# A change to a kernel

A Trainium2 kernel in raw Bass. Each change is traced through the code before it is run; then its result is given, and at the end why.

## The inputs

From the reference program:

~~~python
D_MODEL = 1024
BATCH = 1
SEQ = 512
DEPTH = 1
HGRN_HEADS = 4
HGRN_HEAD_DIM = 128
HGRN_WIDTH = HGRN_HEADS * HGRN_HEAD_DIM
HGRN_CHUNK = 64
FOX_HEADS = 8
FOX_HEAD_DIM = 64
FOX_WIDTH = FOX_HEADS * FOX_HEAD_DIM
FOX_QBLOCK = 128
PEER_HEADS = 8
PEER_DK = 256
PEER_DK_HALF = PEER_DK // 2
N_KEYS = 128
N_EXPERTS = N_KEYS * N_KEYS
PEER_TOPK = 16
PEER_CHUNK = 128
RMS_EPS = 1e-6
_IN_SIZES = (HGRN_WIDTH, HGRN_WIDTH, HGRN_WIDTH, HGRN_WIDTH,
             FOX_WIDTH, FOX_WIDTH, FOX_WIDTH, FOX_HEADS,
             D_MODEL, D_MODEL)
IN_WIDTH = sum(_IN_SIZES)
IN_SPLITS = tuple(int(v) for v in np.cumsum(_IN_SIZES)[:-1])
kernel_name = "hgrn2_fox_gated_peer_block"
_drawn_inputs = setup_inputs
def setup_inputs(seed: int = 0) -> dict:
    key = jax.random.key(seed)
    ks = jax.random.split(key, 16)
    f32 = jnp.float32
    nrm = lambda k, shape, s: jax.random.normal(k, shape, f32) * s
    return {
        "x": nrm(ks[0], (BATCH, SEQ, D_MODEL), 1.0),
        "norm_mix_w": 1.0 + nrm(ks[1], (DEPTH, D_MODEL), 0.02),
        "w_in": nrm(ks[2], (DEPTH, D_MODEL, IN_WIDTH), D_MODEL ** -0.5),
        "hgrn_lb_logits": nrm(ks[3], (DEPTH + 1, HGRN_WIDTH), 0.5),
        "hgrn_norm_w": 1.0 + nrm(ks[4], (DEPTH, HGRN_WIDTH), 0.02),
        "fox_f_bias": 2.0 + nrm(ks[5], (DEPTH, FOX_HEADS), 0.5),
        "w_branch_hgrn": nrm(ks[6], (DEPTH, HGRN_WIDTH, D_MODEL), HGRN_WIDTH ** -0.5),
        "w_branch_fox": nrm(ks[7], (DEPTH, FOX_WIDTH, D_MODEL), FOX_WIDTH ** -0.5),
        "w_out": nrm(ks[8], (DEPTH, D_MODEL, D_MODEL), D_MODEL ** -0.5),
        "norm_ffn_w": 1.0 + nrm(ks[9], (DEPTH, D_MODEL), 0.02),
        "peer_w_q": nrm(ks[10], (DEPTH, D_MODEL, PEER_HEADS * PEER_DK), D_MODEL ** -0.5),
        "peer_sub_keys": nrm(ks[11], (DEPTH, PEER_HEADS, 2, N_KEYS, PEER_DK_HALF), PEER_DK_HALF ** -0.5),
        "peer_u": nrm(ks[12], (DEPTH, N_EXPERTS, D_MODEL), D_MODEL ** -0.5),
        "peer_v": nrm(ks[13], (DEPTH, N_EXPERTS, D_MODEL), 0.5),
        "norm_final_w": 1.0 + nrm(ks[14], (D_MODEL,), 0.02),
    }
def setup_inputs(seed=0):
    import zlib
    import numpy as np
    out = dict(_drawn_inputs(seed))
    spreads = {}
    factors = {'hgrn_norm_w': 3.012, 'norm_final_w': 2.874}
    for name, (base, spread) in spreads.items():
        noise = np.random.default_rng([zlib.crc32(name.encode()), seed]).standard_normal(out[name].shape)
        drawn = base * np.exp(spread * noise) if base else spread * noise
        out[name] = __import__('jax').numpy.asarray(drawn.astype(out[name].dtype))
    for name, factor in factors.items():
        out[name] = (out[name] * factor).astype(out[name].dtype)
    return out
~~~

## The kernel

This version passes the check below. Parts that the changes do not touch are left out, as marked.

~~~python
import concourse.bass as bass
from concourse import mybir
from contextlib import ExitStack
F32 = mybir.dt.float32
F32R = mybir.dt.float32r
BF16 = mybir.dt.bfloat16
U32 = mybir.dt.uint32
ALU = mybir.AluOpType
ACT = mybir.ActivationFunctionType
AX = mybir.AxisListType
P = 128
D = 1024
T = 512
KD = D // P
NT = T // P
# ... lines 16 to 18 left out
PH = 8
NK = 128
NC = NK
TOPK = 16
EPS = 1e-6
W = KD * P
LOWEST = -3.0e38
RAW, SPL, RING = 4, 8, 4
LEAD = 4
# ... lines 28 to 42 left out
WO0 = BR0 + KD
WQ0 = WO0 + KD
NQ = PH * 2
U0 = WQ0 + NQ
V0 = U0 + NC
# ... lines 48 to 50 left out
EV_OFFX, EV_OFFY, EV_DIAG, EV_OUT, EV = 2, 3, 9, 10, 11
# ... lines 52 to 64 left out
TB = 32
QUAD = 4
TS = 3
DT = T - P
S0 = TS * P
# ... lines 70 to 76 stand in the diff
LAST = 2
KEPT = 8
# ... lines 79 to 102 left out
def build(nc, xT, w_in, w_ff, c_head, norm_mix, lb_logits, hgrn_norm, fox_bias, w_a, w_b, w_out, norm_ffn, w_q, keys,
          u_t, u_rows, v_tab, norm_final, c_f32, c_mask, c_iota, y):
# ... lines 105 to 111 stand in the diff
    def sem(name):
        return outer.enter_context(nc.semaphore(name))
    with outer:
        raw = sb(outer, "raw", [P, RAW, W])
# ... lines 116 to 121 left out
        bank = [outer.enter_context(nc.psum_tensor(f"bank{i}", [P, T], F32)) for i in range(6)]
# ... lines 123 to 126 left out
        def spl(n, part, cols):
            s = spl_slot(n)
            return spl_a[:, part, s, cols] if s < RING else spl_b[:, part, s - RING, cols]
# ... lines 130 to 135 stand in the diff
            if n < BR0:
                return w_in[:, COLS[n]:COLS[n] + P].rearrange("(k p) c -> p k c", p=P)
            if n < WO0:
# ... lines 139 to 145 left out
            if n < V0:
                return u_t[n - U0, :, :]
# ... lines 148 to 154 stand in the diff
                dst = raw[:, s, :].rearrange("p (k c) -> p k c", k=KD)
                sp.dma_start(dst[:, 0:4, :], w_a[:, c:c + P].rearrange("(k p) c -> p k c", p=P)) \
# ... lines 157 to 162 left out
            else:
                sp.dma_start(raw[:, s, :], unit_source(n)).then_inc(unit_loaded[s], 16)
# ... lines 165 to 168 left out
        def split_hi(eng, n):
            s = n % RAW
            eng.wait_ge(unit_loaded[s], 16 * loads_before(n, s))
            if spl_before(n) is not None:
                eng.wait_ge(unit_used, last_step(spl_before(n)) + 1)
            eng.activation(spl(n, 0, slice(0, W)), raw[:, s, :], ACT.Copy).then_inc(hi_done, 1)
        def split_lo(eng, n):
            eng.wait_ge(hi_done, n + 1)
            eng.tensor_tensor(spl(n, 1, slice(0, W)), raw[:, n % RAW, :],
                              spl(n, 0, slice(0, W)).bitcast(F32), ALU.subtract).then_inc(lo_done, 1)
# ... lines 179 to 190 left out
        ctx = ExitStack()
        with ctx:
# ... lines 193 to 282 left out
            def gpsimd_mixers(pool):
# ... lines 284 to 287 left out
                pool.wait_ge(lo_done, 2)
# ... lines 289 to 300 left out
                for n in range(N_IN):
                    split_lo(pool, n + LEAD)
                    if n == FF0 + 1:
# ... lines 304 to 307 left out
                        pool.tensor_tensor(ff[:, 1, :], ff[:, 1, :], negc[:, :], ALU.add).then_inc(ff_abs, 1)
# ... lines 309 to 312 left out
                    if n == FF0 + 5:
                        pool.wait_ge(lo_done, n + LEAD + 1)
# ... lines 315 to 366 left out
            def hgrn_exp(act_e, e):
                if e >= EV * HH:
                    return
                h, kind = divmod(e, EV)
# ... lines 371 to 390 left out
            def scalar_mixers(act_e):
# ... lines 392 to 395 left out
                for k in range(KD):
# ... lines 397 to 399 left out
                    if k == 1:
# ... lines 401 to 404 left out
                        act_e.activation(spl(0, 0, half_cols[1]), raw[:, 0, half_cols[1]], ACT.Copy) \
                            .then_inc(hi_done, 1)
# ... lines 407 to 420 left out
                for n in range(N_IN):
                    if n >= EARLY and unit_of_step(n) is not None:
                        split_hi(act_e, unit_of_step(n))
                    p, part = divmod(n - FX_STEP0, 3)
# ... lines 425 to 472 left out
            def vector_mixers(dve):
# ... lines 474 to 478 left out
                for k in range(KD):
# ... lines 480 to 483 left out
                    if k == 1:
                        dve.wait_ge(first_hi, 1)
                        dve.tensor_tensor(spl(0, 1, half_cols[0]), raw[:, 0, half_cols[0]],
                                          spl(0, 0, half_cols[0]).bitcast(F32), ALU.subtract).then_inc(first_lo, 1)
# ... lines 488 to 512 left out
                def pre1(e):
# ... lines 514 to 523 left out
                    dve.tensor_tensor(o[:, :, 0, :], mid, c[:, :, 0, :], ALU.subtract).then_inc(hg_diff, 1)
# ... lines 525 to 549 left out
                def post(e):
                    h, kind = divmod(e, EV)
# ... lines 552 to 583 left out
                for n in range(N_IN):
                    pr = pbank(n)
                    if n - 3 in ON_STEP:
                        h = ON_STEP.index(n - 3)
                        dve.wait_ge(on_mm, h + 1)
                        dve.tensor_scalar(cum[:, h, :], mean_bank(h), 1.0 / P, EPS,
                                          ALU.mult, ALU.add).then_inc(on_mean, 1)
# ... lines 591 to 598 left out
                    if n == N_IN - 1:
                        for k in range(KD):
                            dve.wait_ge(ab_hi, k + 1)
                            dve.tensor_tensor(abs_[:, 1, k, :], ab[:, k, :], abs_[:, 0, k, :].bitcast(F32),
                                              ALU.subtract).then_inc(ab_lo, 1)
# ... lines 604 to 629 left out
                    if HF0 < n <= HQ0:
                        f = n - 1
                        dve.wait_ge(f_sig, f + 1)
                        dve.tensor_scalar(cum[:, f, :], kk[:, f, :], lbt[:, 5, f:f + 1], lbt[:, 4, f:f + 1],
                                          ALU.mult, ALU.add).then_inc(f_ready, 1)
# ... lines 635 to 657 left out
                    if n == FF0 + 5:
                        dve.wait_ge(ff_log, 1)
                        dve.tensor_tensor_scan(negc[:, :], ff[:, 1, :], ff[:, 0, :], 0.0,
                                               ALU.mult, ALU.subtract).then_inc(ff_scan, 1)
# ... lines 662 to 666 left out
                    p, part = divmod(n - FX_STEP0, 3)
# ... lines 668 to 686 left out
            def tensor_mixers(pe):
                def project(n):
                    if n:
                        pe.wait_ge(lo_done, last_step(n) + 1)
# ... lines 691 to 693 left out
                    if HI0 <= n < FF0:
                        i, s0 = n % 4, (n & ~3) % SPL
                        t = slice(i * P, (i + 1) * P)
                        half = spl_a if s0 < RING else spl_b
# ... lines 698 to 701 left out
                    elif n == 0:
                        for k in range(KD):
# ... lines 704 to 706 left out
                            if k == 4:
                                pe.wait_ge(lo_done, 1)
# ... lines 709 to 720 left out
                def hgrn_mm(e):
                    h, kind = divmod(e, EV)
# ... lines 723 to 806 left out
                for n in range(N_IN):
# ... lines 808 to 820 left out
                    p, part = divmod(n - FX_STEP0, 3)
# ... lines 822 to 834 left out
        ctx = ExitStack()
        with ctx:
            abs_ = sb(ctx, "ab_split", [P, 2, KD, T], F32R)
            gate = sb(ctx, "gate", [P, 2, 2, T])
            part = sb(ctx, "part", [P, 2, T])
            mbuf = sb(ctx, "mbuf", [P, 2, T])
            xbuf = sb(ctx, "xbuf", [P, 2, T])
            sqb = sb(ctx, "sqb", [P, 2, T])
            nb = sb(ctx, "nb", [P, 2, T])
# ... lines 844 to 849 stand in the diff
            sg_ready, br_free, m_ready, m_hi, m_lo = (sem("sg_ready"), sem("br_free"), sem("m_ready"),
                                                      sem("m_hi"), sem("m_lo"))
            mchain = sem("mchain")
            h_ready, h_sq, h_sum, h_ms, h_mean, h_root = sem("h_ready"), sem("h_sq"), sem("h_sum"), sem("h_ms"), \
# ... lines 854 to 862 left out
            def sync_queries(sp):
                def gates(c):
# ... lines 865 to 875 left out
                for n in range(BR0, U0):
# ... lines 877 to 884 left out
                    if 0 <= c < KD - 2:
                        sp.wait_ge(h_ready, c + 1)
# ... lines 887 to 890 left out
                store_scores(sp, NQ - 2)
                store_scores(sp, NQ - 1)
# ... lines 893 to 898 stand in the diff
                    act_e.wait_ge(row_done, k + 1 if k < HH else HH)
                    if k >= HH:
                        act_e.wait_ge(fx_out, k - HH + 1)
                    act_e.activation(abs_[:, 0, k, :], ab[:, k, :], ACT.Copy).then_inc(ab_hi, 1)
                for n in range(BR0, U0):
# ... lines 904 to 911 left out
                    elif n < WQ0:
                        c = n - WO0
                        act_e.wait_ge(h_ready, c + 1)
# ... lines 915 to 921 left out
                        act_e.wait_ge(hw_ready, c + 1)
# ... lines 923 to 934 stand in the diff
                    dve.wait_ge(unit_used, BR0 + c + 1)
                    for b in range(2):
                        ins = dve.tensor_tensor(part[:, b, :], bank[2 * ((c + 1) % 2) + b][:, :], gate[:, c % 2, b, :],
# ... lines 938 to 943 left out
                    dve.tensor_tensor(act[:, 1, c, :], mbuf[:, c % 2, :], act[:, 0, c, :].bitcast(F32),
                                      ALU.subtract).then_inc(m_lo, 1)
                for c in range(KD):
                    dve.wait_ge(xres_in[c % 2], 16 * (c // 2 + 1))
                    dve.wait_ge(unit_used, WO0 + c + 1)
                    dve.tensor_tensor(ab[:, c, :], bank[4 + c % 2][:, :], xbuf[:, c % 2, :], ALU.add) \
                        .then_inc(h_ready, 1)
                    dve.wait_ge(h_ready, c + 1)
# ... lines 952 to 962 left out
                    dve.tensor_tensor(abs_[:, 1, c, :], mbuf[:, c % 2, :], abs_[:, 0, c, :].bitcast(F32),
                                      ALU.subtract).then_inc(hw_lo, 1)
                dve.wait_ge(h_ms, 1)
                dve.tensor_scalar(nb[:, 0, :], bank[6][:, :], 1.0 / D, EPS, ALU.mult, ALU.add).then_inc(h_mean, 1)
# ... lines 967 to 976 left out
                for j in range(NQ):
# ... lines 978 to 982 left out
                    if j < KD:
# ... lines 984 to 990 left out
                        dve.tensor_tensor(act[:, 1, j, :], mbuf[:, j % 2, :], act[:, 0, j, :].bitcast(F32),
                                          ALU.subtract).then_inc(x2_lo, 1)
# ... lines 993 to 995 left out
            def tensor_queries(pe):
                for c in range(KD):
                    n = BR0 + c
                    pe.wait_ge(lo_done, n + 1)
# ... lines 1000 to 1011 left out
                for c in range(KD):
                    n = WO0 + c
                    pe.wait_ge(lo_done, n + 1)
                    if c >= 2:
                        pe.wait_ge(h_ready, c - 1)
# ... lines 1017 to 1033 left out
                for j in range(NQ):
                    n = WQ0 + j
                    pe.wait_ge(lo_done, n + 1)
# ... lines 1037 to 1047 left out
                pe.wait_ge(lo_done, U0 + 1)
                pe.wait_ge(x2_lo, KD)
                pe.wait_ge(qt_ready, NQ - 1)
                unit_product(bank[0][:, 0:DT], U0, act, cols=slice(0, DT)).then_inc(unit_used, 1)
# ... lines 1052 to 1075 left out
        gates_in = mixbuf[:, 0:8 * DT].rearrange("p (s b c t) -> p s b c t", s=2, c=4, t=TB)
# ... lines 1077 to 1081 left out
        g_row = sb(outer, "g_row", [P, SLOTS])
        a_row = sb(outer, "a_row", [P, SLOTS])
        v_rows = v_tab.rearrange("a b d -> (a b) d")
        mix_in = [sem("mix_in0"), sem("mix_in1")]
        gelu_stored = [sem(f"gelu_stored{i}") for i in range(4)]
        expert_ready = sem("expert_ready")
        row_in = [sem(f"row_in{i}") for i in range(ROWS)]
        row_used = sem("row_used")
# ... lines 1090 to 1096 stand in the diff
            half, c = part_no % 2, expert_chunk(4 * part_no)
            for s in range(4):
                sp.wait_ge(gelu_stored[s], 16 * (c // 4 + 1))
            sp.dma_start(gelu_in[:, half, :, :], gelu_d[c:c + 4, :, :].rearrange("c p t -> p c t")) \
                .then_inc(mix_in[half], 16)
        def gather(pool, g):
            if g < SLOTS:
                pool.wait_ge(expert_ready, g // (2 * TOPK) + 1)
# ... lines 1105 to 1107 left out
            pool.indirect_dma_start(out=rows[:, g % ROWS, :], out_offset=None,
                                    in_=u_rows[:, :] if g < SLOTS else v_rows,
                                    in_offset=bass.IndirectOffsetOnAxis(ap=expert[:, s:s + 1], axis=0)) \
                .then_inc(row_in[g % ROWS], 16)
        def u_dot(dve, g, x):
            row = rows[:, g % ROWS, :]
# ... lines 1114 to 1116 left out
        ctx = ExitStack()
        with ctx:
# ... lines 1119 to 1124 left out
            top_i = sb(ctx, "top_i", [P, 2, 2, TOPK], U32)
            pair_v = sb(ctx, "pair_v", [P, 2, PH, TOPK])
            pair_i = sb(ctx, "pair_i", [P, 2, TOPK], U32)
# ... lines 1128 to 1135 stand in the diff
            hot_words = hot[:, :, :, :, :].rearrange("p q s t k -> p (q s t k)")
            acc = hot_words[:, 0:2 * D].rearrange("p (h d) -> p h d", h=2)
# ... lines 1138 to 1140 left out
            iota_in = sem("iota_in")
            sc_loaded = [sem(f"sc_loaded{i}") for i in range(PAIRS)]
            heads_read = sem("heads_read")
            z_free = sem("z_free")
# ... lines 1145 to 1150 stand in the diff
            def small(at):
                return bank[3][:, at:at + 4 * TOPK]
            iota = bank[3][:, 0:P]
            rank = small(P).bitcast(U32).rearrange("p (a s k) -> p a s k", a=2, s=2)
            key_f = small(P + 4 * TOPK).rearrange("p (a s k) -> p a s k", a=2, s=2)
            top_v0 = bank[3][:, P + 8 * TOPK:P + 10 * TOPK].rearrange("p (a k) -> p a k", a=2)
            gsum = bank[3][:, P + 10 * TOPK:P + 10 * TOPK + 2 * PH].rearrange("p (s h) -> p s h", s=2)
# ... lines 1158 to 1180 stand in the diff
                sem("row_sum"), sem("f_sq"), sem("f_bias"), sem("f_root"), sem("f_inv"), sem("f_wide"),
                sem("f_out"), sem("stored"))
# ... lines 1183 to 1188 left out
            def _(sp):
                def scores(m):
                    if m >= PAIRS:
                        sp.wait_ge(heads_read, m - PAIRS + 1)
                    sp.dma_start(scb[:, m % PAIRS, :, :, :].rearrange("p h s k -> p (h s) k"),
                                 scores_d[TILES[m // 4], :, 4 * (m % 4):4 * (m % 4) + 4, :]) \
                        .then_inc(sc_loaded[m % PAIRS], 16)
# ... lines 1196 to 1202 stand in the diff
                    for m in range(PAIRS, 16):
# ... lines 1204 to 1211 stand in the diff
                    if U0 + LOAD_LEAD + j < N_UNITS:
                        load_unit(sp, U0 + LOAD_LEAD + j)
                    if j == FINAL_W_AT:
                        sp.wait_ge(tk_slots, NT)
# ... lines 1216 to 1223 left out
                for i in range(TS):
                    for half in range(2):
# ... lines 1226 to 1229 left out
                        sp.dma_start(y[i * P:(i + 1) * P, half * T:(half + 1) * T],
                                     rows[:, i, half * T:(half + 1) * T]).then_inc(stored, 16)
# ... lines 1232 to 1242 stand in the diff
            def _(act_e):
                def weight_hi(j):
                    act_e.wait_ge(a_mult, j + 1)
                    if j >= AWS:
                        act_e.wait_ge(unit_used, V0 + j - AWS + 1)
                    act_e.activation(aws[:, 0, j % AWS, :], aw[:, j % 2, :], ACT.Copy).then_inc(a_hi, 1)
                for j in range(NC):
                    n = U0 + j
                    split_hi(act_e, n + LEAD)
                    act_e.wait_ge(unit_used, n + 1)
# ... lines 1253 to 1259 stand in the diff
                    act_e.activation(z, bank[j % 2][:, 0:DT], ACT.Gelu).then_inc(z_free, 1)
                    for q in range(NQUAD):
                        if QUAD_AT[q] != j:
# ... lines 1263 to 1265 left out
                        if at == 0 and b >= 2:
                            act_e.wait_ge(stage_stored[b % 2], 16 * (b // 2))
# ... lines 1268 to 1270 left out
                        if at == TB - QUAD:
                            act_e.wait_ge(quad_out, q + 1)
                            act_e.dma_start(dense_d[b, :, :], stage[:, b % 2, :, :].rearrange("p c t -> p (c t)")) \
                                .then_inc(stage_stored[b % 2], 16)
# ... lines 1275 to 1290 left out
                    if j == NC - 3:
                        act_e.wait_ge(row_used, SLOTS)
# ... lines 1293 to 1307 left out
                for i in range(TS):
                    for half in range(2):
                        act_e.wait_ge(bank_final, 2 * i + half + 1)
                        act_e.activation(square[:, half, :], out_bank[i][half][:, :], ACT.Square,
                                         accum_out=fin[:, i, half:half + 1]).then_inc(f_sq, 1)
# ... lines 1313 to 1320 left out
            def _(dve):
                count = [0]
                made = [0, 0]
                def mark(ins):
                    count[0] += 1
                    ins.then_inc(tchain, 1)
                def settle(hold=False):
                    dve.wait_ge(tchain, count[0])
                    if hold:
                        dve.nop(nofuse=True)
                def dots(n):
                    for g in range(made[0], made[0] + n):
                        u_dot(dve, g, x_rows[:, :, :].rearrange("p b t -> p (b t)"))
                    made[0] += n
                def quads(n):
                    for q in range(made[1], made[1] + n):
                        if q >= HOTS:
                            dve.wait_ge(quad_done, q - HOTS + 1)
                        cols = slice(q * QUAD, (q + 1) * QUAD)
                        dve.tensor_tensor(hot[:, q % HOTS, :, :, :],
                                          iota.unsqueeze(1).unsqueeze(1).to_broadcast([P, 2, QUAD, NK]),
# ... lines 1342 to 1352 stand in the diff
                    rest = [knock[:, l * n:(l + 1) * n] for l in range(len(lists))]
                    for values, index, src in lists:
# ... lines 1355 to 1373 left out
                def retrieve_pair(i, p):
# ... lines 1375 to 1394 left out
                    mark(dve.tensor_scalar(rank[:, :, 1, :], pair_i[:, :, :], TOPK - 1, None, ALU.bitwise_and))
                    settle()
                    mark(dve.tensor_copy(rank_f[:, :, :, :], rank[:, :, :, :]))
# ... lines 1398 to 1404 stand in the diff
                                           .unsqueeze(3).to_broadcast([P, 4, TOPK, TOPK]),
                                           ranks, ALU.is_equal))
# ... lines 1407 to 1425 left out
                def shift(i):
# ... lines 1427 to 1432 stand in the diff
                    mark(dve.tensor_reduce(gsum[:, 0, :], e, AX.X, ALU.add))
# ... lines 1434 to 1454 stand in the diff
                        dve.wait_ge(a_lo, j - 1)
                    dve.tensor_tensor(aw[:, j % 2, :].rearrange("p (b t) -> p b t", t=TB),
                                      gelu_in[:, half, j % 4, :].rearrange("p (b t) -> p b t", t=TB),
                                      gates_in[:, half, :, j % 4, :], ALU.mult).then_inc(a_mult, 1)
                def weight_lo(j):
                    dve.wait_ge(a_hi, j + 1)
                    dve.tensor_tensor(aws[:, 1, j % AWS, :], aw[:, j % 2, :], aws[:, 0, j % AWS, :].bitcast(F32),
                                      ALU.subtract).then_inc(a_lo, 1)
                def add_row(g):
                    s = g - SLOTS
                    row = rows[:, g % ROWS, :]
                    dve.wait_ge(row_in[g % ROWS], 16 * (g // ROWS + 1))
                    if s == 0:
                        dve.wait_ge(row_h, 1)
                        dve.scalar_tensor_tensor(out=acc[:, 0, :], in0=row, scalar=a_row[:, 0:1], in1=row_bank,
                                                 op0=ALU.mult, op1=ALU.add).then_inc(row_used, 1)
                    elif s == 1:
                        dve.tensor_scalar(acc[:, 1, :], row, a_row[:, 1:2], None, ALU.mult).then_inc(row_used, 1)
# ... lines 1473 to 1477 left out
                for i in range(NT):
                    for p in range(PH // 2):
                        if i and p == 1:
                            slots_out(i - 1)
                        retrieve_pair(i, p)
# ... lines 1483 to 1496 stand in the diff
                weight(1)
                weight_lo(0)
                weight_lo(1)
                dve.wait_ge(z_gelu, 1)
# ... lines 1501 to 1507 stand in the diff
                    for s in range(min(SLOTS, j * SLOTS // ROW_STEPS), min(SLOTS, (j + 1) * SLOTS // ROW_STEPS)):
                        add_row(SLOTS + s)
# ... lines 1510 to 1513 left out
                    if j == NC - 4:
                        dve.wait_ge(row_used, 2 * SLOTS)
                        dve.tensor_tensor(acc[:, 0, :], acc[:, 0, :], acc[:, 1, :], ALU.add).then_inc(row_sum, 1)
                    if j == NC - 3:
                        dve.wait_ge(f_sq, 1)
                        dve.tensor_scalar(fin[:, TS, BIAS:BIAS + 1], fin[:, TS, SUM_SQ0:SUM_SQ0 + 1], 1.0 / D, EPS,
                                          ALU.mult, ALU.add).then_inc(f_bias, 1)
# ... lines 1521 to 1527 left out
                for i in range(TS):
# ... lines 1529 to 1532 left out
                    dve.tensor_scalar(fin[:, i, BIAS:BIAS + 1], fin[:, i, SUM_SQ0:SUM_SQ0 + 1], 1.0 / D, EPS,
                                      ALU.mult, ALU.add).then_inc(f_bias, 1)
# ... lines 1535 to 1542 left out
            def _(pe):
# ... lines 1544 to 1549 left out
                def expert_product(j, i):
                    for half in range(2):
                        d = slice(half * T, (half + 1) * T)
                        t = slice(i * P, (i + 1) * P)
                        ins = passes(out_bank[i][half][:, :], aws[:, 0, j % AWS, t], aws[:, 1, j % AWS, t],
                                     spl(V0 + j, 0, d), spl(V0 + j, 1, d), False, j == NC - 1)
                        if j == NC - 1:
# ... lines 1557 to 1568 stand in the diff
                    for q in range(NQUAD):
                        if QUAD_AT[q] != j:
# ... lines 1571 to 1573 left out
                            pe.wait_ge(quad_out, q - 1)
                        for t in range(QUAD):
# ... lines 1576 to 1582 stand in the diff
                                ins = nc.tensor.transpose(bank[2][:, a * P:(a + 1) * P],
                                                          slot[:, i % 2, a, :, :].rearrange("p h k -> p (h k)"), ident)
                            ins.then_inc(tk_tr, 1)
                pe.wait_ge(quad_out, NQUAD)
                residual(out_bank[0], 0, False)
                residual(out_bank[1], 1, False)
                pe.wait_ge(row_used, SLOTS)
                residual([x_rows[:, 0, :], x_rows[:, 1, :]], TS, True).then_inc(row_h, 1)
                for j in range(NC - LAST):
                    expert_ready_for(j)
                    for i in range(TS):
                        if j == 0 and i == 2:
                            pe.wait_ge(z_free, NC)
# ... lines 1596 to 1603 left out
def kernel(x, norm_mix_w, w_in, hgrn_lb_logits, hgrn_norm_w, fox_f_bias, w_branch_hgrn, w_branch_fox,
# ... lines 1605 to 1626 left out
    arrays = {
# ... lines 1628 to 1642 left out
        "u_rows": c(peer_u[0]),
        "v_tab": c(peer_v[0].reshape(NK, NC, D)),
# ... lines 1645 to 1651 stand in the diff
            for n, a in arrays.items()}
    y = nc.dram_tensor("out_y", (T, D), F32, kind="ExternalOutput").ap()
# ... lines 1654 to 1656 left out
~~~

## The check

Each version is built for the chip and then run in the instruction-level simulator with its race detector on. The run must end, and the outputs must be finite and agree with the reference within bounds. A version can fail by a data race, a semaphore race, a deadlock, NaN or inf, wrong values, a read of memory that it has not written, or a refusal by the build. The simulator fills memory that was never written with NaN and refuses most reads of bytes that still belong to an earlier tile.

## Change 1, to the kernel above

~~~diff
--- before.py
+++ after.py
@@ -70,7 +70,13 @@
 TILES = [3, 0, 1, 2]
 SLOTS = PH * TOPK
 ROWS = 6
-NQUAD = DT // QUAD
+PLACED = 1
+DB = (DT - P) // TB
+NQUAD = (DT - P) // QUAD
+VEC_PIECE = [66, 68, 70, 73, 75, 78, 80, 83, 87, 90, 93, 95, 98, 100, 102, 105, 107, 110, 112, 114, 117, 119, 121,
+             124, 126, 128, 129, 130, 132, 134, 135, 137]
+VEC_UNIT = [44, 46, 48, 50, 52, 54, 56, 58, 62, 64, 66, 68, 70, 72, 74, 76, 78, 80, 82, 84, 86, 88, 90, 92, 94, 98,
+            100, 102, 104, 106, 108, 110]
 HOTS = 4
 PAIRS = 3
 AWS = 3
@@ -105,7 +111,9 @@
     gates_d = nc.dram_tensor("gates_raw", (16, P, T), F32, kind="Internal").ap()
     scores_d = nc.dram_tensor("key_scores", (NT, P, NQ, NK), F32, kind="Internal").ap()
     gelu_d = nc.dram_tensor("gelu_ux", (NC, P, DT), F32, kind="Internal").ap()
-    dense_d = nc.dram_tensor("dense_gates", (DT // TB, P, NC * TB), F32, kind="Internal").ap()
+    dense_d = nc.dram_tensor("dense_gates", (DB, P, NC * TB), F32, kind="Internal").ap()
+    placed_d = nc.dram_tensor("placed_gates", (P * NC * P, 1), F32, kind="Internal").ap()
+    placed_rows = placed_d.rearrange("(p x) o -> p (x o)", p=P)
     outer = ExitStack()
     def sb(ctx, name, shape, dt=F32):
         return ctx.enter_context(nc.sbuf_tensor(name, shape, dt))
@@ -130,6 +138,12 @@
         unit_loaded = [sem(f"unit_loaded{i}") for i in range(RAW)]
         ab_hi, ab_lo = sem("ab_hi"), sem("ab_lo")
         hi_done, lo_done, unit_used = sem("hi_done"), sem("lo_done"), sem("unit_used")
+        vec_lo, placed_zero = sem("vec_lo"), sem("placed_zero")
+        def wait_lo(eng, n):
+            if n - U0 in VEC_UNIT:
+                eng.wait_ge(vec_lo, VEC_UNIT.index(n - U0) + 1)
+            else:
+                eng.wait_ge(lo_done, n + 1 - sum(m < n - U0 for m in VEC_UNIT))
         def unit_source(n):
             if n == FF0:
                 return w_ff.rearrange("(k p) c -> p k c", p=P)
@@ -148,7 +162,7 @@
             return v_tab[:, expert_chunk(n - V0), :]
         def load_unit(sp, n):
             if n >= RAW:
-                sp.wait_ge(lo_done, n - RAW + 1)
+                wait_lo(sp, n - RAW)
             s = n % RAW
             if BR0 <= n < WO0:
                 c = (n - BR0) * P
@@ -844,6 +858,8 @@
             scs = sb(ctx, "scs", [P, 2, NT, NK])
             key_t = sb(ctx, "key_t", [P, NQ, NK])
             qt = sb(ctx, "qt", [P, 2, T])
+            blank = sb(ctx, "blank", [P, 2 * P])
+            blank_ready = sem("blank_ready")
             keys_in = sem("keys_in")
             gate_in = [sem("gate_in0"), sem("gate_in1")]
             xres_in = [sem("xres_in0"), sem("xres_in1")]
@@ -893,6 +909,9 @@
             def gpsimd_queries(pool):
                 for n in range(BR0, U0):
                     split_lo(pool, n + LEAD)
+                    if n == WO0:
+                        pool.wait_ge(h_ready, 1)
+                        pool.memset(blank[:, :], 0.0).then_inc(blank_ready, 1)
             def scalar_queries(act_e):
                 for k in range(KD):
                     act_e.wait_ge(g_done, k + 1 if k < HH else HH)
@@ -923,12 +942,19 @@
                         act_e.activation(abs_[:, 0, c, :], mbuf[:, c % 2, :], ACT.Copy).then_inc(hw_hi, 1)
                     else:
                         k = n - WQ0
+                        if k < 4:
+                            act_e.wait_ge(blank_ready, 1)
+                            part = placed_rows[:, k * NC * P // 4:(k + 1) * NC * P // 4]
+                            act_e.dma_start(part.rearrange("p (r x) -> p r x", x=2 * P),
+                                            blank[:, :].unsqueeze(1).to_broadcast([P, NC // 8, 2 * P])) \
+                                .then_inc(placed_zero, 16)
                         if k == 0:
                             act_e.wait_ge(h_mean, 1)
                             act_e.activation(nb[:, 1, :], nb[:, 0, :], ACT.Sqrt).then_inc(h_root, 1)
                         if k < KD:
                             act_e.wait_ge(x2_ready, k + 1)
                             act_e.activation(act[:, 0, k, :], mbuf[:, k % 2, :], ACT.Copy).then_inc(x2_hi, 1)
+                act_e.wait_ge(placed_zero, 64)
             def vector_queries(dve):
                 for c in range(KD):
                     dve.wait_ge(sg_ready, c + 1)
@@ -1090,7 +1116,9 @@
         z_gelu, a_ready = sem("z_gelu"), sem("a_ready")
         def mix_gates(sp, part_no):
             half, c = part_no % 2, expert_chunk(4 * part_no)
-            sp.dma_start(gates_in[:, half, :, :, :].rearrange("p b c t -> p b (c t)"),
+            sp.dma_start(gates_in[:, half, 0:4, :, :].rearrange("p b c t -> p (b c t)"),
+                         placed_rows[:, c * P:(c + 4) * P]).then_inc(mix_in[half], 16)
+            sp.dma_start(gates_in[:, half, 4:, :, :].rearrange("p b c t -> p b (c t)"),
                          dense_d[:, :, c * TB:(c + 4) * TB].rearrange("b p x -> p b x")) \
                 .then_inc(mix_in[half], 16)
         def mix_gelu(sp, part_no):
@@ -1128,8 +1156,10 @@
             rank_f = sb(ctx, "rank_f", [P, 2, 2, TOPK])
             slot = sb(ctx, "slot", [P, 2, 3, PH, TOPK])
             expert_f = sb(ctx, "expert_f", [P, 2, TOPK])
-            slot_t = sb(ctx, "slot_t", [P, 3, DT])
-            iota_f = sb(ctx, "iota_f", [P, P])
+            slot_t = sb(ctx, "slot_t", [P, 3, DT - P])
+            place = sb(ctx, "place", [P, SLOTS], U32)
+            place_g = sb(ctx, "place_g", [P, SLOTS])
+            iota_f = sb(ctx, "iota_f", [P, 2, P])
             scb = sb(ctx, "scb", [P, PAIRS, 2, 2, NK])
             aw = scb[:, :, :, :, :].rearrange("p m h s k -> p (m h s k)")[:, 0:2 * DT].rearrange("p (j t) -> p j t", j=2)
             hot = sb(ctx, "hot", [P, HOTS, 2, QUAD, NK])
@@ -1145,6 +1175,7 @@
             tk_shift, tk_exp, tk_slots, tk_tr = sem("tk_shift"), sem("tk_exp"), sem("tk_slots"), sem("tk_tr")
             tchain = sem("tchain")
             hot_ready, hotg_ready = sem("hot_ready"), sem("hotg_ready")
+            placed_in = sem("placed_in")
             quad_done = sem("quad_done")
             quad_out = sem("quad_out")
             stage_stored = [sem("stage_stored0"), sem("stage_stored1")]
@@ -1158,23 +1189,28 @@
             GATES_MIX_AT = [119, 122]
             FINAL_W_AT = 96
             SCORES_AT = [0, 0, 0, 8, 14, 19, 24, 30, 35, 41, 46, 52, 58, 64, 70, 76]
-            EXP_AT = [20, 41, 63, 85]
-            SLOTS_AT = [None, 43, 65, 91]
-            GATHER_AT = [6, 6, 6, 7, 7, 7, 8, 11, 12, 13, 14, 15, 16, 17, 18, 20, 21, 22, 22, 23, 25, 26, 27, 27,
-                         28, 29, 30, 31, 32, 33, 33, 34, 35, 36, 37, 38, 39, 39, 40, 41, 42, 43, 44, 45, 46, 47,
-                         49, 50, 51, 52, 54, 55, 56, 57, 59, 60, 61, 63, 64, 65, 66, 68, 69, 71, 72, 73, 75, 76,
-                         77, 79, 80, 81, 83, 84, 90, 90, 91, 91, 92, 92, 93, 94, 94, 95, 95, 96, 96, 97, 97, 98,
-                         98, 99, 99, 100, 100, 101, 101, 102, 102, 103, 103, 104, 104, 105, 105, 106, 106, 107,
-                         107, 108, 108, 109, 109, 110, 110, 111, 111, 112, 112, 113, 113, 114, 114, 115, 115, 116,
-                         116, 117]
-            PAIR_DOTS = [0, 2, 4, 4, 6, 6, 6, 6, 6, 4, 4, 4, 4, 4, 4, 4]
-            PAIR_QUADS = [0, 0, 0, 0, 0, 0, 0, 0, 0, 8, 8, 8, 8, 8, 8, 8]
+            EXP_AT = [18, 39, 66, 93]
+            SLOTS_AT = [None, None, 68, 97]
+            GATHER_AT = [3, 3, 3, 4, 4, 4, 5, 8, 9, 10, 11, 12, 13, 14, 15, 17, 18, 19, 20, 21, 22, 23, 24, 24, 25,
+                         26, 27, 28, 29, 29, 30, 31, 32, 33, 34, 35, 35, 36, 37, 38, 40, 41, 42, 43, 45, 46, 47,
+                         48, 49, 50, 51, 52, 54, 54, 55, 56, 57, 59, 60, 61, 61, 63, 64, 65, 66, 67, 68, 69, 71,
+                         72, 74, 76, 76, 78, 79, 81, 82, 83, 85, 86, 88, 89, 90, 92, 93, 96, 96, 97, 97, 98, 98,
+                         99, 99, 100, 100, 101, 101, 102, 102, 103, 103, 104, 104, 105, 105, 106, 106, 107, 107,
+                         108, 108, 109, 109, 110, 110, 111, 111, 112, 112, 113, 113, 114, 114, 115, 115, 116, 116,
+                         117]
+            PUT_AT = [41, 42, 42, 42, 43, 44, 44, 44, 44, 45, 46, 46, 46, 47, 48, 48, 49, 50, 50, 50, 51, 52, 52,
+                      52, 53, 53, 54, 54, 55, 57, 58, 58, 59, 60, 60, 60, 62, 62, 62, 62, 63, 64, 64, 64, 65, 66,
+                      66, 66, 67, 68, 68, 68, 69, 70, 70, 70, 70, 71, 72, 72, 72, 73, 73, 74, 75, 75, 76, 76, 76,
+                      77, 77, 78, 78, 78, 78, 79, 80, 80, 80, 80, 81, 82, 82, 82, 82, 83, 84, 84, 84, 84, 84, 85,
+                      86, 86, 86, 87, 88, 88, 88, 88, 89, 90, 90, 90, 90, 91, 92, 93, 94, 94, 94, 94, 96, 96, 96,
+                      96, 98, 98, 98, 98, 98, 100, 100, 100, 102, 102, 102, 104]
+            PAIR_DOTS = [0, 2, 4, 4, 6, 6, 6, 6, 6, 6, 6, 6, 6, 5, 5, 5]
+            PAIR_QUADS = [0, 0, 0, 0, 0, 0, 0, 0, 0, 0, 0, 0, 0, 6, 8, 8]
             PIECES = 8
-            QUAD_AT = [49, 50, 50, 51, 52, 52, 53, 54, 54, 55, 56, 56, 57, 57, 58, 59, 59, 60, 61, 61, 62, 62, 63,
-                       64, 65, 65, 66, 67, 67, 68, 69, 69, 70, 71, 71, 72, 72, 73, 74, 75, 75, 76, 77, 77, 78, 78,
-                       79, 80, 80, 81, 82, 83, 83, 84, 85, 86, 86, 87, 88, 89, 89, 90, 91, 91, 94, 94, 95, 95, 96,
-                       96, 97, 97, 99, 99, 100, 100, 101, 102, 102, 103, 104, 104, 105, 105, 107, 107, 108, 108,
-                       109, 109, 110, 110, 112, 112, 113, 113]
+            QUAD_AT = [75, 76, 77, 78, 80, 81, 82, 82, 83, 84, 84, 86, 86, 88, 88, 89, 90, 91, 91, 92, 93, 94, 95,
+                       95, 96, 96, 97, 97, 99, 99, 100, 101, 102, 102, 103, 103, 104, 105, 105, 106, 107, 107, 108,
+                       108, 109, 109, 110, 111, 112, 112, 113, 113, 114, 115, 115, 116, 117, 117, 118, 118, 119,
+                       119, 120, 120]
             a_mult, a_hi, a_lo = sem("a_mult"), sem("a_hi"), sem("a_lo")
             bank_final, row_h, final_in = sem("bank_final"), sem("row_h"), sem("final_in")
             row_sum, f_sq, f_bias, f_root, f_inv, f_wide, f_out, stored = (
@@ -1196,7 +1232,7 @@
                 for s in range(2):
                     sp.wait_ge(sc_stored[s], 16 * (NQ // 2))
                 scores(0)
-                sp.dma_start(iota_f[:, :], c_iota).then_inc(iota_in, 16)
+                sp.dma_start(iota_f[:, :, :].rearrange("p a k -> p (a k)"), c_iota).then_inc(iota_in, 16)
                 for m in range(1, PAIRS):
                     scores(m)
                 for j in range(2 * NC):
@@ -1204,8 +1240,9 @@
                         if SCORES_AT[m] == j:
                             scores(m)
                     if j == GATES_MIX_AT[0]:
+                        sp.wait_ge(placed_in, 16 * SLOTS)
                         for half in range(2):
-                            sp.wait_ge(stage_stored[half], 16 * (DT // TB // 2))
+                            sp.wait_ge(stage_stored[half], 16 * (DB // 2))
                     for part_no in range(2):
                         if GATES_MIX_AT[part_no] == j:
                             mix_gates(sp, part_no)
@@ -1232,11 +1269,25 @@
                 sp.wait_ge(stored, 16 * (2 * TS + 1))
             @block.gpsimd
             def _(pool):
+                def put(k):
+                    if k == 0:
+                        pool.wait_ge(tk_slots, PLACED + 1)
+                        pool.wait_ge(placed_zero, 64)
+                    elif k % TOPK == 0:
+                        pool.wait_ge(placed_in, 16 * k)
+                    pool.indirect_dma_start(out=placed_d[:, :],
+                                            out_offset=bass.IndirectOffsetOnAxis(ap=place[:, k:k + 1], axis=0),
+                                            in_=place_g[:, k:k + 1], in_offset=None, compute_op=ALU.add) \
+                        .then_inc(placed_in, 16)
                 for j in range(NC):
-                    split_lo(pool, U0 + LEAD + j)
+                    if LEAD + j not in VEC_UNIT:
+                        split_lo(pool, U0 + LEAD + j)
                     for g in range(len(GATHER_AT)):
                         if GATHER_AT[g] == j:
                             gather(pool, g)
+                    for k in range(SLOTS):
+                        if PUT_AT[k] == j:
+                            put(k)
                 for g in range(len(GATHER_AT), 2 * SLOTS):
                     gather(pool, g)
             @block.scalar
@@ -1253,7 +1304,7 @@
                     kept = j >= NC - KEPT
                     if j == NC - KEPT:
                         for half in range(2):
-                            act_e.wait_ge(stage_stored[half], 16 * (DT // TB // 2))
+                            act_e.wait_ge(stage_stored[half], 16 * (DB // 2))
                     if j >= 4 and not kept:
                         act_e.wait_ge(gelu_stored[j % 4], 16 * (j // 4))
                     z = gelu_in[:, j // 4 % 2, j % 4, :] if kept else gl[:, j % 4, :]
@@ -1342,11 +1393,18 @@
                                           slot_t[:, 0:2, cols].unsqueeze(3).to_broadcast([P, 2, QUAD, NK]),
                                           ALU.is_equal).then_inc(hot_ready, 1)
                     made[1] += n
+                def low_part(piece):
+                    if piece in VEC_PIECE:
+                        n = U0 + VEC_UNIT[VEC_PIECE.index(piece)]
+                        dve.wait_ge(hi_done, n + 1)
+                        dve.tensor_tensor(spl(n, 1, slice(0, W)), raw[:, n % RAW, :],
+                                          spl(n, 0, slice(0, W)).bitcast(F32), ALU.subtract).then_inc(vec_lo, 1)
                 def fill(m, x):
                     def share(n):
                         return n * (x + 1) // PIECES - n * x // PIECES
                     if m % 4 == 0 and m and x == 2:
                         normalise(m // 4 - 1)
+                    low_part(PIECES * m + x)
                     quads(share(PAIR_QUADS[m]))
                     dots(share(PAIR_DOTS[m]))
                 def top16(lists, n, m, x):
@@ -1398,7 +1456,7 @@
                     settle()
                     if m == 0:
                         dve.wait_ge(iota_in, 16)
-                        mark(dve.tensor_copy(iota, iota_f[:, :]))
+                        mark(dve.tensor_copy(iota, iota_f[:, 0, :]))
                         settle()
                     mark(dve.tensor_tensor(pick[:, :, :, :],
                                            rank_f[:, :, :, :].rearrange("p a s k -> p (a s) k")
@@ -1427,6 +1485,25 @@
                     dve.tensor_tensor(slot[:, i % 2, 2, :, :], pair_v[:, i % 2, :, :],
                                       pair_v[:, i % 2, :, 0:1].to_broadcast([P, PH, TOPK]), ALU.subtract) \
                         .then_inc(tk_shift, 1)
+                def place_index():
+                    row = slot[:, PLACED % 2, 0, :, :].rearrange("p h k -> p (h k)")
+                    chunk = slot[:, PLACED % 2, 1, :, :].rearrange("p h k -> p (h k)")
+                    mark(dve.tensor_copy(place[:, :], chunk))
+                    settle()
+                    mark(dve.tensor_scalar(place[:, :], place[:, :], 3, None, ALU.bitwise_and))
+                    settle()
+                    mark(dve.tensor_copy(place_g[:, :], place[:, :]))
+                    mark(dve.scalar_tensor_tensor(out=row, in0=row, scalar=float(NC * P), in1=iota_f[:, 1, :],
+                                                  op0=ALU.mult, op1=ALU.add))
+                    settle()
+                    mark(dve.scalar_tensor_tensor(out=row, in0=chunk, scalar=float(P), in1=row,
+                                                  op0=ALU.mult, op1=ALU.add))
+                    settle()
+                    mark(dve.scalar_tensor_tensor(out=row, in0=place_g[:, :], scalar=float(TB - P), in1=row,
+                                                  op0=ALU.mult, op1=ALU.add))
+                    settle()
+                    mark(dve.tensor_copy(place[:, :], row))
+                    settle()
                 def normalise(i):
                     e = slot[:, i % 2, 2, :, :]
                     dve.wait_ge(tk_exp, i + 1)
@@ -1434,21 +1511,24 @@
                     settle()
                     mark(dve.reciprocal(gsum[:, 1, :], gsum[:, 0, :]))
                     settle()
-                    gates = e if i else g_row[:, :].rearrange("p (h k) -> p h k", h=PH)
+                    if i == PLACED:
+                        place_index()
+                    flat = {0: g_row, PLACED: place_g}
+                    gates = flat[i][:, :].rearrange("p (h k) -> p h k", h=PH) if i in flat else e
                     dve.tensor_tensor(gates, e, gsum[:, 1, :].unsqueeze(2).to_broadcast([P, PH, TOPK]), ALU.mult) \
                         .then_inc(tk_slots, 1)
                 def slots_out(i):
-                    if i == 0:
+                    if i <= PLACED:
                         return
-                    dve.wait_ge(tk_tr, i)
-                    cols = slice(TILES[i] * P, (TILES[i] + 1) * P)
+                    dve.wait_ge(tk_tr, i - PLACED)
+                    cols = slice((i - PLACED - 1) * P, (i - PLACED) * P)
                     mark(dve.tensor_copy(slot_t[:, :, cols],
                                          bank[2][:, 0:3 * P].rearrange("p (a t) -> p a t", a=3)))
                     settle()
                 def weight(j):
                     half = j // 4 % 2
                     if j % 4 == 0:
-                        dve.wait_ge(mix_in[half], 16 + 32 * (j // 8))
+                        dve.wait_ge(mix_in[half], 32 + 48 * (j // 8))
                     if j < KEPT:
                         dve.wait_ge(z_free, NC - KEPT + j + 1)
                     if j >= 2:
@@ -1483,14 +1563,15 @@
                         if i == 0:
                             expert_rows(p)
                     shift(i)
-                quads(8)
+                quads(6)
                 dots(4)
                 normalise(NT - 1)
                 dots(2)
                 slots_out(NT - 1)
-                for step in range(16):
+                for step in range(18):
+                    low_part(PIECES * NT * PH // 2 + step)
                     quads(2)
-                    dots(2 + step % 2)
+                    dots(min(2 + step % 2, SLOTS - made[0]))
                 dots(SLOTS - made[0])
                 assert made == [SLOTS, NQUAD], made
                 weight(0)
@@ -1501,7 +1582,7 @@
                 dve.tensor_tensor(a_row[:, :], a_row[:, :], g_row[:, :], ALU.mult) \
                     .then_inc(a_ready, 1)
                 dve.wait_ge(a_ready, 1)
-                dve.wait_ge(lo_done, V0 + LEAD)
+                wait_lo(dve, V0 + LEAD - 1)
                 for j in range(NC):
                     if j + 2 < NC:
                         weight(j + 2)
@@ -1557,12 +1638,12 @@
                             ins.then_inc(bank_final, 1)
                     return ins
                 def expert_ready_for(j):
-                    pe.wait_ge(lo_done, V0 + j + 1)
+                    wait_lo(pe, V0 + j)
                     pe.wait_ge(a_lo, j + 1)
                 for j in range(NC):
                     n = U0 + j
                     if j >= 1:
-                        pe.wait_ge(lo_done, n + 1)
+                        wait_lo(pe, n)
                         if j >= 2:
                             pe.wait_ge(z_free, j - 1)
                         unit_product(bank[j % 2][:, 0:DT], n, act, cols=slice(0, DT)).then_inc(unit_used, 1)
@@ -1576,7 +1657,7 @@
                             ins = nc.tensor.matmul(bank[4 + q % 2][:, t * P:(t + 1) * P], hot[:, q % HOTS, 0, t, :],
                                                    hot[:, q % HOTS, 1, t, :], start=True, stop=True)
                         ins.then_inc(quad_done, 1)
-                    for i in range(1, NT):
+                    for i in range(PLACED + 1, NT):
                         if SLOTS_AT[i] == j:
                             pe.wait_ge(tk_slots, i + 1)
                             for a in range(3):
@@ -1645,7 +1726,9 @@
         "norm_final": c(np.broadcast_to(norm_final_w, (P, D))),
         "c_f32": c_f32.astype(np.float32),
         "c_mask": c(np.stack(masks, axis=1).reshape(P, 8 * P).astype(np.float32)),
-        "c_iota": c(np.broadcast_to(np.arange(P, dtype=np.float32), (P, P))),
+        "c_iota": c(np.concatenate([np.broadcast_to(np.arange(P, dtype=np.float32), (P, P)),
+                                    np.broadcast_to((t[0] // TB * P + t[0] % TB).astype(np.float32)[:, None], (P, P))],
+                                   axis=1)),
     }
     nc = bacc.Bacc("TRN2", target_bir_lowering=False, num_devices=1)
     args = {n: nc.dram_tensor("in_" + n, a.shape, mybir.dt.from_np(a.dtype), kind="ExternalInput").ap()
~~~

### Trace

1. Hunks in order.
 - Constants: PLACED=1, DB=(384-128)/32=8, NQUAD=256/4=64, lists VEC_PIECE and VEC_UNIT.
 - DRAM: dense_d shrinks to 8 blocks; placed_d is new.
 - Semaphores vec_lo and placed_zero; `wait_lo`; load_unit uses it.
 - Queries: `blank` and blank_ready; a Pool memset; four ACT zeroing DMAs.
 - mix_gates makes two DMAs per part.
 - SBUF: slot_t narrower; place, place_g new; iota_f doubled. Semaphore placed_in.
 - New schedules EXP_AT, SLOTS_AT, GATHER_AT, PUT_AT, PAIR_*, QUAD_AT.
 - SP: iota load, waits for placed_in and `DB // 2`. Pool: `put`, skipped splits. ACT: wait of `DB // 2`.
 - DVE: low_part, iota copy, place_index, normalise, slots_out, mix_in counts, tail loop.
 - PE: wait_lo, transposes from i=2. Host: wider c_iota.

2. Zeroing. Each quarter is 128*128/4 = 4096 columns, so r=16 of x=256, matching `[P, NC // 8, 2 * P]`. Pool memsets after h_ready 1, ACT waits blank_ready, and four DMAs give 64, which ACT awaits. Can Pool stall for ever at WO0? By then it has split up to WO0+4, and the first h_ready needs only unit WO0, so it moves on. The local name `part` in scalar_queries hides the outer tensor; whether lines 904-911 use that name is not shown.

3. Addresses. place = row*16384 + (t//32*128 + t%32) + chunk*128 + (chunk&3)*(-96). For chunk = c+cc with c a multiple of 4 this is c*128 + b*128 + cc*32 + t within the row, the layout of `gates_in[:, half, 0:4]` as b, c, t. All values stay below 2^24, so fp32 is exact. Every partial step that is reread is settled. place_g serves first as chunk&3; its last read is settled before the gates overwrite it.

4. Do two accumulating DMAs meet on one address? Within a head the 16 experts differ, and tokens differ by partition. Across heads one expert can repeat; `elif k % TOPK == 0` waits placed_in 16*k with exactly k puts issued, so all have landed. The Trainium skill's DMA page says an accumulate loses data beside another access of the same bytes unless the earlier semaphore is awaited; that wait is here. `put(0)` waits tk_slots 2 and placed_zero 64.

5. mix_in. Part 0 has two gate DMAs and one gelu DMA: 48. `32 + 48 * (j // 8)` replaces `16 + 32 * (j // 8)`. The earlier formula read 16 after the first part's gate DMA alone, with the first gelu chunks kept in SBUF, and 32 more later; the new one adds 16 for the additional DMA each time. Consistent.

6. wait_lo. VEC_PIECE holds 23+9=32 entries and VEC_UNIT 26+6=32. A Pool unit n waits n+1 minus the vector units before it, which matches the skipped splits in `if LEAD + j not in VEC_UNIT`. Unit 44 is at piece 66: hi comes from ACT j=40, after EXP_AT 39, which needs shift(1) at piece 63. Piece 95, unit 68: ACT j=64, before EXP 66. Piece 126, unit 94: ACT j=90, before EXP 93. Piece 128, unit 98: ACT j=94, with shift(3) already done. No cycle here.

7. Gathers. Dots made by the end of pair 15 are 79, and gather 78 is at j=85, below 93. Pair 11 ends with dot 57, gather at j=59, below 66. Pool at j=41 waits tk_slots 2 from piece 66, before which only dots through 34 are made. These pass.

8. Quads on the DVE side. 6+8+8+6+36 = 64, matching NQUAD. slots_out(2) comes before pair 13's first quad, and 28 quads precede slots_out(3), within the 32 of tile 2. Quad 21 at piece 127 needs quad_done for quad 17 at PE j=91; lo 90 is at piece 121. The HOTS ring does not close a loop here.

9. Quads on ACT. Count QUAD_AT: 23 + 20 + 18 + 3 = 64. The last row, "119, 120, 120", gives quad 61 at j=119 and quads 62 and 63 at j=120. Blocks are TB/QUAD = 8 quads, so block 7 is quads 56 to 63. Its store is issued in the ACT loop at `if at == TB - QUAD`, i.e. by quad 63, at j=120, with `.then_inc(stage_stored[b % 2], 16)` on stage_stored[1].

10. Which wait counts that store? In the same loop: `if j == NC - KEPT:` with NC=128, KEPT=8, so j=120, then `act_e.wait_ge(stage_stored[half], 16 * (DB // 2))` = 64. For half 1 the stores are blocks 1, 3, 5, 7, each 16; before j=120 only blocks 1, 3, 5 are issued, value 48.

11. Does the wait stand before the quad loop? It precedes `z = gelu_in...`, the Gelu activation, and then `for q in range(NQUAD): if QUAD_AT[q] != j`. So ACT stops at j=120 on stage_stored[1] >= 64, and the instruction that would raise it to 64 sits behind it on the same in-order stream. Nothing else printed increments stage_stored. Half 0 (blocks 0, 2, 4, 6; quad 55 at 117) reaches 64; half 1 cannot.

12. Was this met in the earlier schedule? There the last QUAD_AT was 113, so all twelve blocks were stored before j=120 and 16*6 could be reached. The new list moves the last two quads onto the very iteration of the wait.

13. The stall spreads: SP at GATES_MIX_AT[0]=119 waits the same 64, so mix_in never rises, DVE stops in weight(0), and PE stops for lack of quad_out 64. Every path leads back to ACT.

14. Remaining places. SBUF: slot_t loses 1536 bytes, place and place_g add 1024 and iota_f 512, net zero in that context; blank adds 1 KiB in the queries context. The operands of place_index are SBUF tensors and immediates on VectorE. Whether `t[0]` in the host code is a row of 128 is not shown.

15. Weighing: the ACT self-wait at j=120 is certain on every schedule; unseen names and a detector's view of the indirect adds are only possible. Forecast: the run is expected to hang on stage_stored[1].

Verdict before the run: it deadlocks (chance of passing: 3 in 100).

### Result

The version deadlocked.

~~~text
DeadlockException: Deadlock detected!
simulate(): machine quiescent with 50 timeline(s) still parked — deadlock:
  core 0 I-11296: parked on SemWait { wait: SyncWait { sync_type: semaphore, id: 205, ant_name: Some("mix_in0"), wait_mode: sem_ge_imm, wait_value: Some(32), wait_reg: None }, receive_overhead_ns: 11 }
  core 0 I-16050: parked on SemWait { wait: SyncWait { sync_type: semaphore, id: 226, ant_name: Some("z_free"), wait_mode: sem_ge_imm, wait_value: Some(121), wait_reg: None }, receive_overhead_ns: 29 }
~~~

## Trying a fix

Steps 9 to 11 found this fault. `mix_in0` at 32 is `weight(0)` awaiting the gate loads; `z_free` at 121 is PE's `j - 1` at j=122, matching ACT stopped before Gelu 120. Quads 62 and 63 must precede that wait, which guards the `gelu_in` writes.

~~~diff
--- before.py
+++ after.py
@@ -1211,5 +1211,5 @@
                        95, 96, 96, 97, 97, 99, 99, 100, 101, 102, 102, 103, 103, 104, 105, 105, 106, 107, 107, 108,
                        108, 109, 109, 110, 111, 112, 112, 113, 113, 114, 115, 115, 116, 117, 117, 118, 118, 119,
-                       119, 120, 120]
+                       119, 119, 119]
             a_mult, a_hi, a_lo = sem("a_mult"), sem("a_hi"), sem("a_lo")
             bank_final, row_h, final_in = sem("bank_final"), sem("row_h"), sem("final_in")
~~~

All four block 7 stores' quads now stand at or before j=119, so `stage_stored[1]` can reach 64 before ACT's j=120 wait. PE issues product 119 before quads 60 to 63, and ACT drains them in order, so the two-bank ring advances. DVE makes the last quads after 58 and 59, which PE handles at j=118. The remaining risk is a race or wrong value in the later mixing that the deadlock hid. Chance of passing: 82 in 100.

The patched version passed the check.

The pass confirms the cure: block 7's store is issued before its wait, and no race, deadlock or wrong value followed; the patched version was not run on a chip. No wait and no part of the change is given up; quads 62 and 63 move one iteration earlier, so j=119 carries four. "All four block 7 stores' quads" is false: block 7 is one store of eight quads; half 1 counts four stores. That the wait guards the `gelu_in` writes rests on left-out lines, which place `gelu_in` and `stage`; the patch keeps the wait where it stood. The other hunks were not tested alone.

## Why change 1 failed

The rule comes from the code: one engine runs its stream in order, so a full-count wait must stand after every instruction of that engine that feeds the count. Before the change QUAD_AT ended at 113, so all twelve stores were issued well ahead of the wait at j=120.

The Trainium skill's hang page lists unsatisfiable semaphore waits as a cause of hangs, so a chip would hang too (not run).

The trace in hindsight. The forecast of a hang was right. Steps 9 to 12 decided it, and the cause named there is the real one.

Step 5, "Part 0 has two gate DMAs and one gelu DMA: 48", is false: the wait for j=0 is 32, and the Gelu results of the last `KEPT` units, which `weight` takes at `j < KEPT`, are written straight into `gelu_in`, so the first part of each half has only its two gate DMAs.

Step 11, "quad 55 at 117", is false: QUAD_AT gives 116.

Step 13, "PE stops for lack of quad_out 64", is false: the message fits PE stopped earlier, inside its unit loop, on `z_free`.

Steps 2 and 14 left two unseen points open, the name `part` and `t[0]`. The pass of the patched version settles both as far as the simulator goes, since the patch alters neither.

To carry over. When a schedule table is retimed, compare its entries with every fixed-iteration wait on the same engine that counts its stores: each store that the count needs must be issued before that wait in the engine's own order. A wait for that count on another engine, such as SP's at its j=119, must likewise not hold back an instruction that those stores need.
